# A change to a kernel

A Trainium2 kernel in raw Bass. Each change is traced through the code before it is run; then its result is given, and at the end why.

## The inputs

From the reference program:

~~~python
D_MODEL = 1024
BATCH = 1
SEQ = 1024
DEPTH = 1
N_META = 16
GLA_WIDTH = D_MODEL // 2
GLA_HEADS = 4
GLA_DV = GLA_WIDTH // GLA_HEADS
GLA_DK = GLA_DV // 2
GLA_QK = GLA_HEADS * GLA_DK
GATE_RANK = 16
GATE_NORM = 16.0
CHUNK = 64
SUB = 16
CONV_CH = D_MODEL - GLA_WIDTH
CONV_K = 3
D_FF = 4 * D_MODEL
EPS = 1e-6
PROJ_SIZES = (GLA_QK, GLA_QK, GLA_WIDTH, GLA_WIDTH, GATE_RANK, CONV_CH, CONV_CH, CONV_CH)
PROJ_WIDTH = 2 * GLA_QK + 2 * GLA_WIDTH + GATE_RANK + 3 * CONV_CH
_first_inputs = first_inputs
_narrow_inputs = first_inputs
HEAD_DIM = 64
W_FOX = (D_MODEL * 3 // 8) // HEAD_DIM * HEAD_DIM
N_HEADS_FOX = W_FOX // HEAD_DIM
CONV_CH_2 = D_MODEL // 4
W_DIL = D_MODEL - W_FOX - CONV_CH_2
N_HEADS_DIL = W_DIL // HEAD_DIM
DILATION_PAIRS = ((128, 1), (512, 4), (2048, 16))
CONV_K_2 = 31
FFN_CONV_K = 3
D_FF_2 = ((8 * D_MODEL // 3 + 127) // 128) * 128
Q_BLOCK = 128
OFF_QA = 0
OFF_KA = OFF_QA + W_FOX
OFF_VA = OFF_KA + W_FOX
OFF_FA = OFF_VA + W_FOX
def setup_inputs(seed=0):
    out = dict(first_inputs(seed))
    for name, value in second_inputs(seed + 1).items():
        if name != "x":
            out[name + "_2"] = value
    for name, value in third_inputs(seed + 2).items():
        if name != "x":
            out[name + "_3"] = value
    return out
def setup_inputs(seed=0):
    import zlib
    import numpy as np
    out = dict(_drawn_inputs(seed))
    spreads = {}
    factors = {'norm1_pre_3': 3.638, 'norm1_post_3': 3.91, 'b_pool_3': 3.636}
    for name, (base, spread) in spreads.items():
        noise = np.random.default_rng([zlib.crc32(name.encode()), seed]).standard_normal(out[name].shape)
        drawn = base * np.exp(spread * noise) if base else spread * noise
        out[name] = jnp.asarray(drawn.astype(out[name].dtype))
    for name, factor in factors.items():
        out[name] = (out[name] * factor).astype(out[name].dtype)
    return out
~~~

## The kernel

This version passes the check below. Parts that the changes do not touch are left out, as marked.

~~~python
from contextlib import ExitStack
import numpy as np
import concourse.bass as bass
from concourse import mybir
F = mybir.dt.float32
R = mybir.dt.float32r
BF = mybir.dt.bfloat16
U8 = mybir.dt.uint8
ALU = mybir.AluOpType
ACT = mybir.ActivationFunctionType
AX = mybir.AxisListType
MUL, ADD, SUB, MAX, MIN = ALU.mult, ALU.add, ALU.subtract, ALU.max, ALU.min
P = 128
S = 1024
NMETA = 16
# ... lines 16 to 26 stand in the diff
          or n >= 18 and (n - 18) % 12 in range(1, 7) or n == 61]
assert len(EARLY) + len(ROW_AT) == 44
# ... lines 29 to 33 left out
    at = 0
# ... lines 35 to 45 left out
        self.sem, self.step, self.n, self.at = sem, step, 0, {}
    def inc(self, *names):
        self.n += self.step
        for name in names:
            assert self.at.get(name, self.n) == self.n, name
            self.at[name] = self.n
        return self.sem, self.step
# ... lines 53 to 59 left out
    def wait_ge(self, sem, value):
        if value > self.passed.get(sem.name, 0):
            self.passed[sem.name] = value
            self.e.wait_ge(sem, value)
# ... lines 64 to 72 left out
def v3(ap, n):
    return ap.rearrange("p (a b) -> p a b", a=n)
def half(hf):
    return slice(512 * hf, 512 * hf + 512)
# ... lines 77 to 82 left out
    def mlp(up, dn, name_up, name_dn, sizes, pairs=False, aux=(), aux_at=()):
# ... lines 84 to 193 left out
def build(nc, d, out):
    ctx = ExitStack()
    with ctx:
# ... lines 197 to 199 left out
        XO, HO = base, base + 32768
        GO = HO + 65536
        WO = GO + 65536
        RO = WO + 24576
        TO = RO + 4096
        CO = TO + 12288
        def at(name, off, shape, dt=F):
            return nc.alloc_sbuf_tensor_at(name, list(shape), dt, offset=off)
# ... lines 208 to 216 left out
        X = at("X", XO, [P, 8, S])
        HH, HL = at("HH", HO, [P, 8, S], R), at("HL", HO + 32768, [P, 8, S], R)
        GH, GL = at("GH", GO, [P, 8, S], R), at("GL", GO + 32768, [P, 8, S], R)
        raw = [at(f"raw{i}", WO + 4096 * i, [P, 1024]) for i in range(4)]
        wlo = [at(f"wlo{i}", WO + 4096 * i, [P, 1024], R) for i in range(4)]
        whi = [at(f"whi{i}", WO + 16384 + 4096 * i, [P, 1024], R) for i in range(2)]
        RT = at("RT", RO, [P, S])
        T = [at(f"T{i}", TO + 4096 * i, [P, S]) for i in range(3)]
        ps = [ctx.enter_context(nc.psum_tensor(f"ps{i}", [P, 1024], F)) for i in range(3)]
        misc = ctx.enter_context(nc.psum_tensor("ps3", [P, 1024], F))
# ... lines 227 to 246 left out
        pbias, lz, gains = (at("pbias", meta_at, [P, 48]), at("lz", meta_at + 192, [P, 16]),
# ... lines 248 to 283 left out
        FM, SRD = at("FM", HO + 15 * 4096 + 3456, [P, 2, 4, 2]), at("SRD", HO + 15 * 4096 + 3520, [P, 8])
        SRF = at("SRF", HO + 15 * 4096 + 3552, [P, 8])
# ... lines 286 to 324 left out
        msc = nc.dram_tensor("msc", (S, 36), F, kind="Internal").ap()
        csc = nc.dram_tensor("csc", (6, S), F, kind="Internal").ap()
        wl = stream(d)
# ... lines 328 to 336 stand in the diff
        OL = {p: at(f"OL{p}", OAT[p] + 8192, [P, 4, 512], R) for p in OAT}
        OF = {p: at(f"OF{p}", OAT[p] + 8192, [P, 4, 512]) for p in OAT}
        AR = [T[1], RT, T[2]]
        TB = [HF[:, 2:4, half(1)], v3(T[1][:], 2), v3(T[2][:], 2), v3(T[0][:], 2)]
        hsc = nc.dram_tensor("hsc", (32, P, S), F, kind="Internal").ap()
# ... lines 342 to 353 stand in the diff
        def raw_of(name):
            n = int(np.prod(wl[widx[name]][1].shape[1:]))
            return raw[widx[name] % 4][:, 0:n]
        def pair_of(t, n):
            return (f"{t}{2 * n}", f"{t}{2 * n + 1}")
        def part(t, n, p):
            a, b = pair_of(t, n)
            if p in ("p5", "p6", "p3"):
                i = ("p5", "p6", "p3").index(p) + 3 * (n % 2)
                return (HXF[:, i, half(1)], HH[:, i, half(1)]) if i < 4 else (HF[:, i - 4, half(1)], HL[:, i - 4, half(1)])
# ... lines 364 to 381 stand in the diff
                return None
            return FIRST[g + 1] + j, j, g % 2
# ... lines 384 to 395 left out
        slot = {}
# ... lines 397 to 432 left out
        def at_of(name):
            return ac(name) if name in ac.at else dv(name)
        def either(name):
            return po(name) if name in po.at else dv(name)
# ... lines 437 to 455 left out
        def tensor(e):
# ... lines 457 to 482 left out
            def begin(name, hi, lo, toks, nk, k0=0, m=P, ks=None, between=None):
# ... lines 484 to 489 left out
                def step(n):
# ... lines 491 to 499 left out
                    for tok in toks(k0 + k):
                        q.wait_ge(*tok)
# ... lines 502 to 506 left out
                        i = e.matmul(o_[0:m, half(hf)], wlo_[k], hi[k0 + k][:, half(hf)], start=False, stop=last)
                    if last:
# ... lines 509 to 515 stand in the diff
                step = begin(name, hi, lo, toks, nk, **more)
                for n in range(nk):
                    step(n)
            def halves(names, hi, lo, toks, nk, k0=0, between=None, along=False):
                parts = []
                for hf in range(2):
                    order = [(n, k) for k in range(nk) for n in range(len(names))] if along else [(n, k) for n in range(len(names)) for k in range(nk)]
                    for n, k in order:
                        if n == len(parts):
                            parts.append((take(names[n]),) + weights(names[n], nk))
                            q.wait_ge(*po("lo " + names[n]))
                        o_, whi_, wlo_ = parts[n]
                        if between:
                            between(names[n], hf, k)
                        for tok in toks(k0 + k, hf):
                            q.wait_ge(*tok)
                        e.matmul(o_[:, half(hf)], whi_[k], hi[k0 + k][:, half(hf)], start=k == 0, stop=False)
                        e.matmul(o_[:, half(hf)], whi_[k], lo[k0 + k][:, half(hf)], start=False, stop=False)
                        i = e.matmul(o_[:, half(hf)], wlo_[k], hi[k0 + k][:, half(hf)], start=False, stop=k == nk - 1)
                        if k == nk - 1:
                            i.then_inc(*pe.inc(names[n] if hf else names[n] + " h0"))
            def fast(t, n):
                bx, bz, by, bw = corners(t, n)
                bank = {"p1": bx, "p2": bx, "p5": bz, "p3": bz, "p6": by, "p7": by, "p4": bw}
                for j, p in enumerate(PARTS):
                    q.wait_ge(*po(f"{t}lo {n} {p}"))
                    if p == "p2":
                        q.wait_ge(*ac(f"{t}s {n}"))
                    elif p == "p7":
# ... lines 545 to 555 stand in the diff
                        e.matmul(bank[p], wh[:, blk(k)], lo, start=False, stop=False, skip_group_check=True)
                        i = e.matmul(bank[p], wl_[:, blk(k)], hi, start=False, stop=k == 3, skip_group_check=True)
                    freed_ = {"p2": pair_of(t, n)[:1], "p7": pair_of(t, n)[1:]}.get(p, ())
                    i.then_inc(*pe.inc(f"{t}{n} {p}", *freed_))
# ... lines 560 to 566 stand in the diff
                job(f"{DN[t]}{g}_{j}", hhs if g % 2 else ghs, hls if g % 2 else gls, lambda k: [either(f"{DN[t]}l {FIRST[g] + k}")], SIZES[g])
            def sums_half(n, hf, at_, *tok):
                for t in tok:
                    q.wait_ge(*t)
                for b in range(4):
                    i = e.matmul(misc[:, at_ + b:at_ + b + 1], T[2][:, blk(4 * hf + b)], ones[:, 0:1], start=(b == 0), stop=True, skip_group_check=True)
                i.then_inc(*pe.inc(f"{n} ss{hf}"))
            def spread_half(n, hf, o_, *tok):
                for t in tok:
                    q.wait_ge(*t)
                for b in range(4 * hf, 4 * hf + 4):
                    i = e.transpose(o_[:, blk(b)], rms[:, 8 + b:9 + b].broadcast_to([P, P]), ident[:])
                i.then_inc(*pe.inc(f"{n} sp{hf}"))
# ... lines 580 to 639 left out
            hhs, hls = [HH[:, k, :] for k in range(8)], [HL[:, k, :] for k in range(8)]
            ghs, gls = [GH[:, k, :] for k in range(8)], [GL[:, k, :] for k in range(8)]
# ... lines 642 to 645 left out
            def h1(k):
# ... lines 647 to 923 left out
            def side(x):
# ... lines 925 to 948 left out
                else:
                    r_, tok = (SRD, dv("rd r")) if x[0] == "rd" else (SRF, dv(f"rf r{x[1]}"))
# ... lines 951 to 1003 left out
            for n, (what, g, j) in enumerate(mlp_plan("fup", "fdn", SIZES2)):
                if what == "up":
# ... lines 1006 to 1010 left out
                    job(f"fupb{m}", hhs, hls, lambda k: [dv(f"hl4 {k}")], 8,
                        between=None if m else lambda k: k == 5 and spread_misc("n4 sp", one, dv("n4 r1")))
# ... lines 1013 to 1071 left out
            def next_norm(name, hf, k):
                if (name, hf, k) == ("fa1_0", 0, 3):
                    sums_half("nm", 1, 512, dv("nm acc7 h1"), ac("nm sd h0"))
                elif (name, hf, k) == ("fa1_0", 0, 6):
# ... lines 1076 to 1095 stand in the diff
                for b in range(4):
                    i = e.matmul(misc[:, 512 + b:513 + b], t_[:, blk(4 + b)], ones[:, 0:1], start=(b == n_ == 0), stop=True, skip_group_check=True)
            i.then_inc(*pe.inc("nf ss1"))
            spread_half("nf", 1, misc, dv("nf r1 h1"))
        def scalar(e):
# ... lines 1101 to 1104 left out
            def highs(upto):
                while todo and widx[todo[0]] <= upto:
                    name = todo.pop(0)
                    q.wait_ge(*dma[f"w{widx[name] % 4}"](name))
# ... lines 1109 to 1116 stand in the diff
                        q.wait_ge(*pe(f"{t}15 p3"))
                    elif name in ("fdn0_6", "fupa6"):
                        q.wait_ge(*pe("fdn0_3" if name == "fdn0_6" else "fdn0_4"))
                    elif ridx[name] >= 2:
                        q.wait_ge(*pe(ring[ridx[name] - 2]))
                    e.activation(whi_of(name), v3(raw_of(name), 2) if name in SPLIT else raw_of(name), ACT.Copy).then_inc(*ac.inc("hi " + name))
            def behind(name):
                highs(widx[name] + 2)
            def square(n, k, x, *tok):
                for t in tok:
                    q.wait_ge(*t)
                if k == 0:
                    e.activation(T[2][:], x, ACT.Square).then_inc(*ac.inc(f"{n} sq0"))
                else:
                    if k > 2:
                        q.wait_ge(*either(f"{n} acc{k - 2}"))
                    e.activation(T[(k - 1) % 2][:], x, ACT.Square).then_inc(*ac.inc(f"{n} sq{k}"))
            def square_off(n, k, x):
                if k > 1:
                    q.wait_ge(*dv(f"{n} accb{k - 1}"))
                e.activation(ps[slot[n + " sq"]][:] if k else T[2][:], x, ACT.Square).then_inc(*ac.inc(f"{n} sq{k}"))
            def root(n, width, double=False):
                q.wait_ge(*pe(n + (" ssb" if double else " ss")))
                e.activation(rms[:, 0:8], misc[:, 512:520], ACT.Sqrt, scale=1.0 / width, bias=epsc[:]).then_inc(*ac.inc(n + " sd"))
                if double:
                    q.wait_ge(*dv(n + " s2"))
                    e.activation(rms[:, 16:24], rms[:, 16:24], ACT.Sqrt, scale=1.0 / width, bias=epsc[:]).then_inc(*ac.inc(n + " sd2"))
# ... lines 1144 to 1148 left out
            def meta_rows(name):
# ... lines 1150 to 1154 left out
                e.activation(x, misc[0:2 * NMETA, 0:x.shape[1]], ACT.Copy).then_inc(*ac.inc(name + " mt"))
            def meta_out(name, dst, *tok):
# ... lines 1157 to 1159 left out
                e.activation(dst, misc[0:dst.shape[0], 512:512 + dst.shape[1]], ACT.Copy).then_inc(*ac.inc(name + " meta"))
            def logsig(n, zs, bias, o_abs, *tok):
# ... lines 1162 to 1165 left out
                e.activation(o_abs, o_abs, ACT.Exp, scale=-1.0).then_inc(*ac.inc(n + " exp"))
# ... lines 1167 to 1171 left out
            def high(n, x, dst, *tok, scale=1.0):
                for t in tok:
                    q.wait_ge(*t)
                e.activation(dst, x, ACT.Copy, scale=scale).then_inc(*ac.inc(n))
            def operands1(t, g):
                for i in range(4):
                    high(f"{t}o5f {i}", OF["p5"][:, i, :], OF["p5"][:, i, :], dv(f"{t}o5d {i}"), scale=g(i))
                for i in range(4):
                    q.wait_ge(*ac(f"{t}o5f {i}"))
                    high(f"{t}o5h {i}", OF["p5"][:, i, :], OH["p5"][:, i, :])
            def operands2(t, i):
# ... lines 1183 to 1189 stand in the diff
                elif p == "p4":
                    q.wait_ge(*dma[f"w{widx[b] % 4}"](b))
# ... lines 1192 to 1209 stand in the diff
                    e.activation(x, x, ACT.Relu, bias=bias(f)).then_inc(*ac.inc(f"{t}r{f}"))
                    q.wait_ge(*ac.now())
                e.activation(x, x, ACT.Square).then_inc(*ac.inc(f"{t}sq {f}"))
            def high_down(t, f, k, up):
# ... lines 1214 to 1230 stand in the diff
                        elif (n, j) == (15, 4):
                            for k in range(8):
                                q.wait_ge(*pe(f"{t}15 p4" if k < 4 else f"{t}15 p7"))
                                high_down(t, k, k, 0)
                highs(following(t, 0))
                fast_square(t, 15, 1, bias)
                fast_square(t, 15, 0, bias)
# ... lines 1238 to 1243 stand in the diff
                    high_down(t, *next_tile(n)[:2], 1 - next_tile(n)[2])
            highs(0)
            q.wait_ge(*dv("tm"))
            e.activation(HM[:, :, 0, :], TM[:], ACT.Copy).then_inc(*ac.inc("hmh"))
            q.wait_ge(*dma["meta"]("meta"))
            highs(1)
            for n in range(2):
                e.activation(SQM[:, :, n, :], XM[:], ACT.Square).then_inc(*ac.inc("sqm" if n else "sqm0"))
            q.wait_ge(*pe("meta ss"))
            e.activation(st[0:2 * NMETA, 0:1], misc[0:2 * NMETA, 0:1], ACT.Sqrt, scale=1.0 / 1024, bias=epsc[0:2 * NMETA, :]).then_inc(*ac.inc("meta sd"))
# ... lines 1254 to 1638 left out
            def mixed(m, hf=None):
# ... lines 1640 to 1642 left out
                q.wait_ge(*pe(f"wo3{m} h0" if hf == 0 else f"wo3{m}"))
# ... lines 1644 to 1646 left out
                e.activation(t[:, h], o_, ACT.Square).then_inc(*ac.inc(f"nm sq{m}{tag}"))
                e.activation(MIX[:, m, h], o_, ACT.Copy, scale=gains[:, 8 + m:9 + m]).then_inc(*ac.inc(f"mix{m}{tag}", *([] if hf == 0 else [f"free wo3{m}"])))
            def root_half(n, hf, at_):
                q.wait_ge(*pe(f"{n} ss{hf}"))
                e.activation(rms[:, 4 * hf:4 * hf + 4], misc[:, at_:at_ + 4], ACT.Sqrt, scale=1.0 / 1024, bias=epsc[:]).then_inc(*ac.inc(f"{n} sd h{hf}"))
# ... lines 1652 to 1665 left out
            for hf in range(2):
                h = half(hf)
                for k in range(8):
                    high(f"hh6 {k} {hf}", X[:, k, h], HH[:, k, h], either(f"x6 {k} {hf}"), pe("wo37"), scale=gains[:, 16 + k:17 + k])
                    if (k, hf) == (1, 0):
                        mixed(7, 1)
# ... lines 1672 to 1677 stand in the diff
                    if k == 0:
                        q.wait_ge(*pe(f"nm ss{hf}"))
                    elif k > 2:
                        q.wait_ge(*either(f"nx acc{k - 2} h{hf}"))
# ... lines 1682 to 1705 stand in the diff
                down("fa1_", n)
                if g == 0:
                    q.wait_ge(*pe(f"fa2_0_{j}"))
                    q.wait_ge(*dma[f"x{j}"]("spill2"))
                    q.wait_ge(*dv("nx acc7 h1"))
                    e.activation(X[:, j, :], ps[slot[f"fa2_0_{j}"]][:], ACT.Copy).then_inc(*ac.inc(f"fa2_ x0 {j}", f"free fa2_0_{j}"))
                elif g == 4 and 0 < j < 6:
                    on_last7(j - 1)
            for hf in range(2):
                h = half(hf)
                for m in (5, 6, 7):
                    q.wait_ge(*dv(f"fa2_ x4 {m} h{hf}"))
                    q.wait_ge(*dv(f"nf acc{m - 2}" if m < 7 else f"nf acc5 h{hf}"))
                    e.activation(T[(m - 1) % 2][:, h], X[:, m, h], ACT.Square).then_inc(*ac.inc(f"nf sq{m} h{hf}"))
                    e.activation(X[:, m, h], X[:, m, h], ACT.Copy, scale=gains[:, 24 + m:25 + m]).then_inc(*ac.inc(f"xg {m} h{hf}"))
                root_half("nf", hf, 512)
        def vector(e):
            q = Waits(e)
            def tt(o, a, b, op, *names):
                e.tensor_tensor(o, a, b, op).then_inc(*dv.inc(*names))
            def stt(o, a, s_, b, op0, op1, *names):
                e.scalar_tensor_tensor(out=o, in0=a, scalar=s_, in1=b, op0=op0, op1=op1).then_inc(*dv.inc(*names))
            def copy(o, a, *names):
                e.tensor_copy(o, a).then_inc(*dv.inc(*names))
            def by_rt(g, dst, *names):
                q.wait_ge(*pe(g))
                e.tensor_tensor(dst, ps[slot[g]][:], RT[:], MUL).then_inc(*dv.inc("free " + g, *names))
            def low(n, x, g, hi, dst):
                q.wait_ge(*ac(n.replace("hl", "hh")))
                e.scalar_tensor_tensor(out=dst, in0=x, scalar=g, in1=hi.bitcast(F), op0=MUL, op1=SUB).then_inc(*dv.inc(n))
# ... lines 1736 to 1751 left out
            def factors(n, double=False):
                s1, r1, s2_, r2, r12 = (rms[:, 8 * i:8 * i + 8] for i in range(5))
# ... lines 1754 to 1935 left out
            def operands1(t):
                for i in range(4):
                    tt(OF["p5"][:, i, :], X[:, i, half(1)], X[:, i, half(0)], SUB, f"{t}o5d {i}")
            def operands2(t, i, g):
                x = X[:, i + 4, :]
                q.wait_ge(*ac(f"{t}o5f {i}"))
                stt(OF["p6"][:, i, :], x[:, half(1)], g(i + 4), OF["p5"][:, i, :], MUL, SUB, f"{t}o6f {i}")
# ... lines 1943 to 1965 stand in the diff
                tt(b1, b1, a1, SUB, f"{t}s7 {n}")
                q.wait_ge(*dv(f"{t}s5 {n}"))
                tt(s2, s1, a1, SUB, f"{t}s6 {n}")
                q.wait_ge(*dv.now())
                tt(s3, a2, s2, SUB, f"{t}s3 {n}")
            def finish(o, x, hf, bias, *names):
                if bias:
                    tt(o, x, RT[:, half(hf)], MUL, *names)
                else:
# ... lines 1975 to 1985 stand in the diff
                    q.wait_ge(*dv.now())
                    tt(hb[:, 1, :], hb[:, 0, :], bz, ADD, f"{t}c22a {n}")
# ... lines 1988 to 1995 left out
                elif p == "p3":
                    tt(ha[:, 1, :], ha[:, 1, :], bz, ADD, f"{t}c12a {n}", *([f"free {t} xz"] if n == 15 else []))
                    q.wait_ge(*dv.now())
                    finish(ha[:, 1, :], ha[:, 1, :], 1, bias, f"{t}c12 {n}")
            def low_down(t, k):
# ... lines 2001 to 2007 stand in the diff
                    fast_step(t, n, "p7", bias)
                    if n == 15:
                        low_down(t, 1)
# ... lines 2011 to 2020 stand in the diff
                if m:
# ... lines 2022 to 2047 left out
                return col("norm_mlp", k)
            q.wait_ge(*pe("wo7"))
# ... lines 2050 to 2058 stand in the diff
                    fast_sums("up", 2)
                drain("up", f, False)
# ... lines 2061 to 2461 left out
            def fc_gain(k):
                return gains[:, 16 + k:17 + k]
            for k in range(8):
# ... lines 2465 to 2482 stand in the diff
                q.wait_ge(*(dv(f"fa2_ x{g - 1} {j}") if g > 1 else first_copy_x(j)))
                if n < 37:
# ... lines 2485 to 2487 left out
            def last_x(m, hf):
                h = half(hf)
                name = f"fa2_4_{m}"
                q.wait_ge(*pe(name if hf else name + " h0"))
                q.wait_ge(*dv(f"fa2_ x3 {m}"))
                tt(X[:, m, h], ps[slot[name]][:, h], X[:, m, h], ADD, f"fa2_ x4 {m} h{hf}")
            def outputs(hf, *ks):
                h = half(hf)
                q.wait_ge(*pe(f"nf sp{hf}"))
# ... lines 2497 to 2523 left out
        def gpsimd(e):
# ... lines 2525 to 2528 left out
            def lows(upto):
                while todo and widx[todo[0]] <= upto:
                    name = todo.pop(0)
                    q.wait_ge(*ac("hi " + name))
                    if name in SPLIT:
                        e.tensor_tensor(v3(wlo_of(name), 2), v3(raw_of(name), 2), whi_of(name).bitcast(F), SUB).then_inc(*po.inc("lo " + name))
                        continue
                    e.tensor_tensor(wlo_of(name), raw_of(name), whi_of(name).bitcast(F), SUB).then_inc(*po.inc("lo " + name))
            def behind(name):
                lows(widx[name] + 2)
            def tt(o, a, b, op, *names):
                e.tensor_tensor(o, a, b, op).then_inc(*po.inc(*names))
# ... lines 2541 to 2545 left out
            def low(n, x, hi, dst, tok):
                q.wait_ge(*tok)
                tt(dst, x, hi.bitcast(F), SUB, n)
# ... lines 2549 to 2559 left out
            e.memset(v3(T[2][:], 8)[:, :, 0:1], 0.0).then_inc(*po.inc("keep"))
# ... lines 2561 to 2580 left out
            def row_tile(name, vec, *tok):
                w_ = raw_of(name).rearrange("p (k m) -> p k m", k=8)
                q.wait_ge(*dma[f"w{widx[name] % 4}"](name))
# ... lines 2584 to 2595 stand in the diff
                    q.wait_ge(*dv(f"{t}s6 {n}"))
                elif p in ("p2", "p6"):
# ... lines 2598 to 2605 stand in the diff
                    low(f"{DN[t]}l {k}", GF[:, k, :], GH[:, k, :], GL[:, k, :], ac(f"{DN[t]}h {k}"))
# ... lines 2607 to 2622 stand in the diff
                down("up", n)
            behind("gg0")
# ... lines 2625 to 2718 left out
            for n in (1, 3, 5, 7):
                q.wait_ge(*dv(f"mixn {n} 0"))
# ... lines 2721 to 2732 stand in the diff
            for hf in range(2):
# ... lines 2734 to 2738 left out
        def sync(e):
# ... lines 2740 to 2816 left out
            def spill(t, f, x, *tok):
                for k in tok:
                    q.wait_ge(*k)
                load(f"h{f % 4}", v3(hsc[f], 2), x, f"{t}h {f}")
            def reload(t, f, k, up, *tok):
                for x in tok:
                    q.wait_ge(*x)
# ... lines 2824 to 2849 stand in the diff
                if f in (0, 2):
                    q.wait_ge(*dma["h1" if f == 0 else "h2"]("uph 29" if f == 0 else "uph 30"))
# ... lines 2852 to 2855 left out
            for n in range(40):
                if n > 32:
                    q.wait_ge(*dv(f"dn x4 {n - 33}"))
# ... lines 2859 to 2863 left out
            q.wait_ge(*dv("dn x4 7"))
# ... lines 2865 to 2943 left out
        (pe, ac, dv, po), dma = counts(Draft)
# ... lines 2945 to 2947 left out
        (pe, ac, dv, po), dma = counts(Count)
# ... lines 2949 to 3073 left out
~~~

## The check

Each version is built for the chip and then run in the instruction-level simulator with its race detector on. The run must end, and the outputs must be finite and agree with the reference within bounds. A version can fail by a data race, a semaphore race, a deadlock, NaN or inf, wrong values, a read of memory that it has not written, or a refusal by the build. The simulator fills memory that was never written with NaN and refuses most reads of bytes that still belong to an earlier tile.

## Change 1, to the kernel above

~~~diff
--- before.py
+++ after.py
@@ -16,11 +16,13 @@
 EPS = 1e-6
 FF2 = 2816
 NPAIR = FF2 // 128
-ADAS = [[2 * n, 2 * n + 1] if n < 24 else [] for n in range(40)]
+ADAS = [[2 * n, 2 * n + 1] if n < 8 else [n + 8] if n < 24 else [2 * n - 16, 2 * n - 15] if n < 32 else [] for n in range(40)]
+assert sum(ADAS, []) == list(range(48))
 PARTS = ("p1", "p5", "p6", "p4", "p7", "p2", "p3")
 DN = {"up": "dn", "fa1_": "fa2_"}
-SIZES, FIRST = [8, 8, 8, 4, 4], [0, 8, 16, 24, 28]
-FAST = {f"{t}{f}" for t in DN for f in range(4, 32)}
+SIZES, FIRST = [8, 4, 4, 8, 8], [0, 8, 12, 16, 24]
+ORD = {"up": 2, "fa1_": 3}
+FAST = {f"{t}{f}" for t in DN for f in range(2 * ORD[t], 32)}
 SPLIT = ("dn0_0", "fa2_0_0")
 EARLY = ("qa1", "qa2", "ka0", "ka1")
 ROW_AT = [n for n in range(2, 62) if n < 5 or 14 <= n < 53 and (n - 14) % 12 < 3
@@ -328,9 +330,10 @@
         widx = {name: i for i, (name, ap, sp_) in enumerate(wl)}
         cut = [name for name, ap, sp_ in wl if sp_ and name not in FAST]
         cidx = {name: i for i, name in enumerate(cut)}
-        ring = [name for name in cut if name != "fa1_1" and name not in SPLIT]
+        ring = [name for name in cut if name not in ("fa1_1", "fa1_3", "fa2_4_7") and name not in SPLIT]
         ridx = {name: i for i, name in enumerate(ring)}
         WX = at("WX", RO, [P, 1024], R)
+        WY = at("WY", GO + 16384, [P, 1024], R)
         HXF, HF, GF = unit("HXF", HO, 0, [P, 8, S]), unit("HF", HO, 8, [P, 8, S]), unit("GF", GO, 8, [P, 8, S])
         OAT = {"p4": GO, "p7": GO + 16384, "p5": GO + 32768, "p6": GO + 49152}
         OH = {p: at(f"OH{p}", OAT[p], [P, 4, 512], R) for p in OAT}
@@ -342,12 +345,12 @@
         def whi_of(name):
             n = int(np.prod(wl[widx[name]][1].shape[1:]))
             if name == "fa2_4_7":
-                return whi[ridx[name] % 2][:, n:2 * n]
+                return HL[:, 0, :]
             if name == "fdn0_6":
                 return whi[ridx["fdn0_5"] % 2][:, n:2 * n]
             if name in SPLIT:
                 return HH[:, 0:2, half(1)]
-            return (WX if name == "fa1_1" else whi[ridx[name] % 2])[:, 0:n]
+            return (WX if name == "fa1_1" else WY if name == "fa1_3" else whi[ridx[name] % 2])[:, 0:n]
         def wlo_of(name):
             n = int(np.prod(wl[widx[name]][1].shape[1:]))
             return wlo[widx[name] % 4][:, 0:n]
@@ -364,18 +367,29 @@
             name, h = {"p1": (a, 0), "p2": (a, 1), "p7": (b, 0), "p4": (b, 1)}[p]
             return raw_of(name)[:, half(h)], wlo_of(name)[:, half(h)]
         def wh_of(t, w):
-            return at_whi[(ridx[f"{t}2"] + w % 4 // 2) % 2][w % 2]
+            return at_whi[(ridx[WAS[t][0]] + w % 4 // 2) % 2][w % 2]
         at_whi = [[whi[i][:, half(h)] for h in range(2)] for i in range(2)]
         def operand(p, k):
             if p in OAT:
                 return OH[p][:, k, :], OL[p][:, k, :]
             k, h = {"p1": (k, 0), "p2": (k + 4, 0), "p3": (k + 4, 1)}[p]
             return HH[:, k, half(h)], HL[:, k, half(h)]
+        WAS = {t: [f"{t}{f}" for f in range(2 * ORD[t]) if f"{t}{f}" in ridx][-2:] for t in DN}
         def corners(t, n):
             xz, yw = ps[slot[t + " xz"]], ps[slot[t + " yw"]]
             return xz[:, half(0)], xz[:, half(1)], yw[:, half(0)], yw[:, half(1)]
-        def hidden(n):
-            return TB[2 * (n % 2)], TB[2 * (n % 2) + 1]
+        def hidden(t, n):
+            i = (n - ORD[t]) % 2
+            return TB[2 * i], TB[2 * i + 1]
+        def earlier(t, n, hf):
+            m = ORD[t]
+            if n > m + 1:
+                return 2 * n - 4 + hf
+            return None if (n, hf) == (m, 0) else max(f for f in range(2 * m) if f % 3 == {(m, 1): 1, (m + 1, 0): 2, (m + 1, 1): 0}[n, hf])
+        def last_tx(t):
+            return dma["h0" if ORD[t] == 2 else "h2"](f"{t}h 28" if ORD[t] == 2 else f"{t}h 30")
+        def spilled(t, f):
+            return dma[f"h{f % 4}"](f"{t}h {f}")
         def next_tile(n):
             g, j = divmod(n, 8)
             if g == 4 or j >= SIZES[g + 1]:
@@ -509,7 +523,7 @@
                         i.then_inc(*pe.inc(name))
                     elif (name, n) == ("zu3", 3):
                         i.then_inc(*pe.inc("zu3 late"))
-                    elif n == 3 and name in ("up3", "fa1_3"):
+                    elif n == 3 and name in [pair_of(t, ORD[t] - 1)[1] for t in DN]:
                         i.then_inc(*pe.inc(name + " half"))
                 return step
             def job(name, hi, lo, toks, nk, **more):
@@ -545,11 +559,11 @@
                         q.wait_ge(*dv(f"{t}u2 {n}"))
                     elif p == "p3":
                         q.wait_ge(*dv(f"{t}c22a {n}"))
-                    elif n > 2:
+                    elif n > ORD[t]:
                         q.wait_ge(*dv({"p1": f"{t}c11 {n - 1}", "p5": f"{t}c12a {n - 1}", "p6": f"{t}u3 {n - 1}", "p4": f"{t}c21a {n - 1}"}[p]))
-                    wh, wl_ = wh_of(t, 7 * (n - 2) + j), part(t, n, p)[1]
+                    wh, wl_ = wh_of(t, 7 * (n - ORD[t]) + j), part(t, n, p)[1]
                     for k in range(4):
-                        if n == 2 and p in OAT:
+                        if n == ORD[t] and p in OAT:
                             q.wait_ge(*either(f"{t}o{p[1]}l {k}"))
                         hi, lo = operand(p, k)
                         e.matmul(bank[p], wh[:, blk(k)], hi, start=k == 0 and p not in ("p2", "p7", "p3"), stop=False, skip_group_check=True)
@@ -560,7 +574,7 @@
             def fast_all(t):
                 take(t + " xz")
                 take(t + " yw")
-                for n in range(2, 16):
+                for n in range(ORD[t], 16):
                     fast(t, n)
             def down(t, n):
                 g, j = divmod(n, 8)
@@ -1076,20 +1090,22 @@
                     spread_half("nm", 1, misc, dv("nm r1 h1"))
                 elif (name, hf, k) == ("fa1_0", 1, 4):
                     sums_half("nx", 0, 0, dv("nx acc7 h0"), dv("mixn 7 0"))
+                elif (name, hf, k) == ("fa1_1", 1, 7):
+                    sums_half("nx", 1, 512, dv("nx acc7 h1"), dv("mixn 7 1"))
             halves(["fa1_0", "fa1_1", "fa1_2"], hhs, hls, lambda k, hf: [dv(f"hl6 {k} {hf}")], 8, between=next_norm, along=True)
-            sums_half("nx", 1, 512, dv("nx acc7 h1"), dv("mixn 7 1"))
             spread_half("nx", 0, misc, dv("nx r1 h0"))
-            spread_half("nx", 1, misc, dv("nx r1 h1"))
             def tail(name, hf, k):
                 if (name, hf, k) == ("fa2_4_6", 1, 0):
                     sums_half("nf", 0, 512, dv("nf acc7 h0"))
-                elif (name, hf, k) == ("fa2_4_6", 1, 1):
+                elif (name, hf, k) == ("fa2_4_6", 1, 2):
                     spread_half("nf", 0, misc, dv("nf r1 h0"))
-            job("fa1_3", hhs, hls, lambda k: [], 8)
+            job("fa1_3", hhs, hls, lambda k: [], 8, between=lambda k: k == 2 and spread_half("nx", 1, misc, dv("nx r1 h1")))
+            for f in range(4, 2 * ORD["fa1_"]):
+                job(f"fa1_{f}", hhs, hls, lambda k: [], 8)
             fast_all("fa1_")
             for n in range(37):
                 down("fa1_", n)
-            halves(["fa2_4_5", "fa2_4_6", "fa2_4_7"], ghs, gls, lambda k, hf: [either(f"fa2_l {FIRST[4] + k}")], 4, between=tail)
+            halves(["fa2_4_5", "fa2_4_6", "fa2_4_7"], ghs, gls, lambda k, hf: [either(f"fa2_l {FIRST[4] + k}")], 8, between=tail)
             q.wait_ge(*ac("nf sd h0"))
             for n_, (t_, tok) in enumerate(((T[2], dv("nf acc5 h1")), (T[1], ac("nf sq6 h1")), (T[0], ac("nf sq7 h1")))):
                 q.wait_ge(*tok)
@@ -1109,8 +1125,10 @@
                     t = "up" if name[:2] == "dn" else "fa1_"
                     if name == "fa1_1":
                         q.wait_ge(*dv("zu3"))
+                    elif name == "fa1_3":
+                        q.wait_ge(*pe("sp3"))
                     elif name == "fa2_4_7":
-                        q.wait_ge(*pe("fa2_4_3"))
+                        q.wait_ge(*pe("fa2_3_7"))
                     elif name in SPLIT:
                         q.wait_ge(*pe(f"{t}14 p6"))
                     elif name in ("dn0_1", "dn0_2", "fa2_0_1", "fa2_0_2"):
@@ -1183,7 +1201,7 @@
                 for p in ("p6", "p4", "p7"):
                     high(f"{t}o{p[1]}h {i}", OF[p][:, i, :], OH[p][:, i, :], dv(f"{t}o{p[1]}f {i}"))
             def fast_hi(t, w):
-                n, p = w // 7 + 2, PARTS[w % 7]
+                n, p = w // 7 + ORD[t], PARTS[w % 7]
                 a, b = pair_of(t, n)
                 if p in ("p1", "p2"):
                     q.wait_ge(*dma[f"w{widx[a] % 4}"](a))
@@ -1192,18 +1210,16 @@
                 else:
                     q.wait_ge(*dv(f"{t}s{p[1]} {n}"))
                 if w > 3:
-                    q.wait_ge(*pe(f"{t}{(w - 4) // 7 + 2} {PARTS[(w - 4) % 7]}"))
+                    q.wait_ge(*pe(f"{t}{(w - 4) // 7 + ORD[t]} {PARTS[(w - 4) % 7]}"))
                 else:
-                    q.wait_ge(*pe(f"{t}2" if w < 2 else f"{t}3"))
+                    q.wait_ge(*pe(WAS[t][w // 2]))
                 e.activation(wh_of(t, w), part(t, n, p)[0], ACT.Copy).then_inc(*ac.inc(f"{t}hi {n} {p}"))
-            def spilled(t, f):
-                return dma[f"h{f % 4}"](f"{t}h {f}")
             def fast_s(t, n):
                 q.wait_ge(*pe(f"{t}{n} p1"))
-                q.wait_ge(*spilled(t, 2 * n - 3))
-                e.activation(hidden(n)[1][:, 1, :], corners(t, n)[0], ACT.Copy).then_inc(*ac.inc(f"{t}s {n}"))
+                q.wait_ge(*spilled(t, earlier(t, n, 1)))
+                e.activation(hidden(t, n)[1][:, 1, :], corners(t, n)[0], ACT.Copy).then_inc(*ac.inc(f"{t}s {n}"))
             def fast_square(t, n, hf, bias):
-                x, f = hidden(n)[hf], 2 * n + hf
+                x, f = hidden(t, n)[hf], 2 * n + hf
                 q.wait_ge(*dv(f"{t}c21 {n}" if hf else f"{t}c12 {n}"))
                 q.wait_ge(*dv(f"{t}c22 {n}" if hf else f"{t}c11 {n}"))
                 if bias:
@@ -1214,17 +1230,18 @@
                 x, o = (HF, HH) if up else (GF, GH)
                 high(f"{DN[t]}h {f}", x[:, k, :], o[:, k, :], dma[f"hr{k if up else 8 + k}"](f"{t}hr {f}"))
             def fast_all(t, bias=None):
-                for w in range(4):
+                for w in range(2 if bias else 0, 4):
                     fast_hi(t, w)
-                for n in range(2, 16):
+                m = ORD[t]
+                for n in range(m, 16):
                     for j in range(7):
-                        if 0 < 7 * (n - 2) + j < 95:
-                            fast_hi(t, 7 * (n - 2) + j + 3)
-                        if n > 2 and j == 0:
+                        if 0 < 7 * (n - m) + j < 7 * (16 - m) - 3:
+                            fast_hi(t, 7 * (n - m) + j + 3)
+                        if n > m and j == 0:
                             fast_square(t, n - 1, 1, bias)
                         elif j == 1:
                             fast_s(t, n)
-                            if n > 2:
+                            if n > m:
                                 fast_square(t, n - 1, 0, bias)
                         if (n, j) == (15, 1):
                             highs(following(t, -1))
@@ -1238,6 +1255,8 @@
             def down(t, n):
                 if n < 39:
                     highs(following(t, n))
+                elif t == "up":
+                    highs(widx["gg0"])
                 if next_tile(n):
                     if n == 0:
                         q.wait_ge(*pe(f"{DN[t]}0_0"))
@@ -1672,6 +1691,8 @@
                         highs(widx["fa1_2"])
                     elif (k, hf) == (5, 0):
                         root_half("nm", 1, 512)
+                    elif (k, hf) == (7, 0):
+                        highs(widx["fa1_3"])
                     elif (k, hf) == (7, 1):
                         root_half("nx", 0, 0)
                     t = T[(k - 1) % 2] if k else T[2]
@@ -1682,24 +1703,49 @@
                     else:
                         q.wait_ge(*dv(f"nm acc7 h{hf}"))
                     e.activation(t[:, h], X[:, k, h], ACT.Square).then_inc(*ac.inc(f"nx sq{k} h{hf}"))
-            operands1("fa1_", lambda i: gains[:, 16 + i:17 + i])
+            q.wait_ge(*pe("fa1_0"))
+            q.wait_ge(*dv("nx acc7 h1"))
+            e.activation(T[0][:], ps[slot["fa1_0"]][:], ACT.Copy).then_inc(*ac.inc("fa1_c0", "free fa1_0"))
+            root_half("nx", 1, 512)
             for i in range(4):
-                operands2("fa1_", i)
-            highs(widx["fa1_3"])
-            root_half("nx", 1, 512)
+                high(f"fa1_o5f {i}", OF["p5"][:, i, :], OF["p5"][:, i, :], dv(f"fa1_o5d {i}"), scale=gains[:, 16 + i:17 + i])
             for hf in range(2):
                 q.wait_ge(*pe(f"nx sp{hf}"))
+                if hf == 0:
+                    q.wait_ge(*pe("fa1_1"))
                 e.activation(RT[:, half(hf)], misc[:, half(hf)], ACT.Copy).then_inc(*ac.inc("nx rt" if hf else "nx rt0"))
             def on_last7(m):
-                square("nf", m, X[:, m, :], dv(f"fa2_ x4 {m}"), *([spilled("fa1_", f) for f in (29, 30, 31)] if m == 0 else []))
+                square("nf", m, X[:, m, :], dv(f"fa2_ x4 {m}"), *([spilled("fa1_", f) for f in (28, 29, 30, 31)] if m == 0 else []))
                 e.activation(X[:, m, :], X[:, m, :], ACT.Copy, scale=gains[:, 24 + m:25 + m]).then_inc(*ac.inc(f"xg {m}"))
             def relu(f):
                 q.wait_ge(*dv(f"fa1_t{f}"))
                 e.activation(T[f % 3][:], T[f % 3][:], ACT.Relu, bias=bias7(f)).then_inc(*ac.inc(f"fa1_r{f}"))
             def bias7(f):
                 return pbias[:, 12 + f:13 + f]
-            for f in range(4):
+            def fa1_square(f):
+                q.wait_ge(*ac(f"fa1_r{f}"))
+                e.activation(T[f % 3][:], T[f % 3][:], ACT.Square).then_inc(*ac.inc(f"fa1_s{f}"))
+            for f in range(3):
                 relu(f)
+                fa1_square(f)
+                high(f"fa1_o5h {f}", OF["p5"][:, f, :], OH["p5"][:, f, :])
+            high("fa1_o5h 3", OF["p5"][:, 3, :], OH["p5"][:, 3, :])
+            highs(widx["fa1_4"])
+            for i in range(4):
+                high(f"fa1_o6h {i}", OF["p6"][:, i, :], OH["p6"][:, i, :], dv(f"fa1_o6f {i}"))
+            relu(3)
+            fa1_square(3)
+            highs(widx["fa1_5"])
+            for i in range(4):
+                high(f"fa1_o4h {i}", OF["p4"][:, i, :], OH["p4"][:, i, :], dv(f"fa1_o4f {i}"))
+            relu(4)
+            fa1_square(4)
+            for w in range(2):
+                fast_hi("fa1_", w)
+            for i in range(4):
+                high(f"fa1_o7h {i}", OF["p7"][:, i, :], OH["p7"][:, i, :], dv(f"fa1_o7f {i}"))
+            relu(5)
+            fa1_square(5)
             fast_all("fa1_", bias7)
             for n in range(40):
                 g, j = divmod(n, 8)
@@ -1943,23 +1989,30 @@
                 q.wait_ge(*dv.now())
                 stt(OF["p4"][:, i, :], x[:, half(0)], g(i + 4), OF["p6"][:, i, :], MUL, SUB, f"{t}o4f {i}")
                 stt(OF["p7"][:, i, :], X[:, i, half(0)], g(i), OF["p6"][:, i, :], MUL, SUB, f"{t}o7f {i}")
+            def operand_lows(t, i):
+                for p, tok in (("p5", f"{t}o6f {i}"), ("p6", f"{t}o7f {i}"), ("p4", f"{t}o4f {i}"), ("p7", f"{t}o7f {i}")):
+                    q.wait_ge(*dv(tok))
+                    q.wait_ge(*ac(f"{t}o{p[1]}h {i}"))
+                    tt(OL[p][:, i, :], OF[p][:, i, :], OH[p][:, i, :].bitcast(F), SUB, f"{t}o{p[1]}l {i}")
             def drain(t, f, bias):
                 x = T[f % 3]
                 q.wait_ge(*pe(f"{t}{f}"))
                 if f > 2:
-                    q.wait_ge(*dma[f"h{f - 3}"](f"{t}h {f - 3}"))
-                if bias:
+                    q.wait_ge(*spilled(t, f - 3))
+                if bias and f == 0:
+                    q.wait_ge(*ac("fa1_c0"))
+                    tt(x[:], x[:], RT[:], MUL, "fa1_t0")
+                elif bias:
                     tt(x[:], ps[slot[f"{t}{f}"]][:], RT[:], MUL, f"{t}t{f}", f"free {t}{f}")
-                    q.wait_ge(*ac(f"{t}r{f}"))
                 else:
                     stt(x[:], ps[slot[f"{t}{f}"]][:], 0.0, RT[:], MAX, MUL, f"{t}t{f}", f"free {t}{f}")
                     q.wait_ge(*dv.now())
-                tt(x[:], x[:], x[:], MUL, f"{t}s{f}")
+                    tt(x[:], x[:], x[:], MUL, f"{t}s{f}")
             def fast_sums(t, n):
                 a, b = pair_of(t, n)
                 q.wait_ge(*dma[f"w{widx[a] % 4}"](a))
                 q.wait_ge(*dma[f"w{widx[b] % 4}"](b))
-                q.wait_ge(*pe(f"{t}{n - 2} p3" if n > 3 else f"{t}3 half"))
+                q.wait_ge(*pe(f"{t}{n - 2} p3" if n > ORD[t] + 1 else pair_of(t, ORD[t] - 1)[1] + " half"))
                 a1, a2, b1, b2 = raw_of(a)[:, half(0)], raw_of(a)[:, half(1)], raw_of(b)[:, half(0)], raw_of(b)[:, half(1)]
                 s1, s2, s3 = (part(t, n, p)[0] for p in ("p5", "p6", "p3"))
                 tt(s1, b1, b2, ADD, f"{t}s5 {n}")
@@ -1975,11 +2028,12 @@
                     stt(o, x, 0.0, RT[:, half(hf)], MAX, MUL, *names)
             def fast_step(t, n, p, bias):
                 bx, bz, by, bw = corners(t, n)
-                ha, hb = hidden(n)
+                ha, hb = hidden(t, n)
                 q.wait_ge(*pe(f"{t}{n} {p}"))
                 if p == "p6":
                     q.wait_ge(*ac(f"{t}s {n}"))
-                    q.wait_ge(*dma[f"h{2 * (n % 2)}"](f"{t}h {2 * n - 4}"))
+                    if n > ORD[t]:
+                        q.wait_ge(*spilled(t, earlier(t, n, 0)))
                     tt(ha[:, 1, :], hb[:, 1, :], by, ADD, f"{t}u2 {n}")
                 elif p == "p7":
                     tt(hb[:, 0, :], hb[:, 1, :], by, ADD, f"{t}u3 {n}")
@@ -2001,7 +2055,7 @@
                 q.wait_ge(*ac(f"{DN[t]}h {k}"))
                 tt(GL[:, k, :], GF[:, k, :], GH[:, k, :].bitcast(F), SUB, f"{DN[t]}l {k}")
             def fast_all(t, bias=False):
-                for n in range(2, 16):
+                for n in range(ORD[t], 16):
                     if n < 15:
                         fast_sums(t, n + 1)
                     fast_step(t, n, "p6", bias)
@@ -2011,10 +2065,10 @@
                     fast_step(t, n, "p2", bias)
                     if n == 15:
                         low_down(t, 3)
+                        low_down(t, 5)
+                        low_down(t, 7)
                     fast_step(t, n, "p4", bias)
                     fast_step(t, n, "p3", bias)
-                low_down(t, 5)
-                low_down(t, 7)
             for m in range(8):
                 q.wait_ge(*dma[f"x{m}"]("load2"))
                 to_x(f"wo{m}", m, f"x2 {m}")
@@ -2050,9 +2104,13 @@
             operands1("up")
             operands2("up", 0, mlp_gain)
             operands2("up", 1, mlp_gain)
+            operand_lows("up", 0)
             factors("n2")
             operands2("up", 2, mlp_gain)
+            operand_lows("up", 1)
             operands2("up", 3, mlp_gain)
+            operand_lows("up", 2)
+            operand_lows("up", 3)
             q.wait_ge(*ac("n2 rt"))
             for f in range(4):
                 if f == 3:
@@ -2465,18 +2523,43 @@
                 q.wait_ge(*at_x6(k))
             q.wait_ge(*pe("wo37"))
             operands1("fa1_")
-            for i in range(4):
-                operands2("fa1_", i, fc_gain)
             factors_half("nx", 1)
             def on_last7(m):
                 square_sum("nf", m)
             def first_copy_x(j):
                 return ac(f"fa2_ x0 {j}")
+            def fresh(p, i):
+                if p == "p6":
+                    q.wait_ge(*ac(f"fa1_o5f {i}"))
+                    stt(OF["p6"][:, i, :], X[:, i + 4, half(1)], fc_gain(i + 4), OF["p5"][:, i, :], MUL, SUB, f"fa1_o6f {i}")
+                    return
+                q.wait_ge(*dv(f"fa1_o6f {i}"))
+                x, g = (X[:, i + 4, half(0)], fc_gain(i + 4)) if p == "p4" else (X[:, i, half(0)], fc_gain(i))
+                stt(OF[p][:, i, :], x, g, OF["p6"][:, i, :], MUL, SUB, f"fa1_o{p[1]}f {i}")
+            def fresh_low(p, i):
+                q.wait_ge(*dv({"p5": f"fa1_o6f {i}", "p6": f"fa1_o7f {i}", "p4": f"fa1_o4f {i}", "p7": f"fa1_o7f {i}"}[p]))
+                q.wait_ge(*ac(f"fa1_o{p[1]}h {i}"))
+                tt(OL[p][:, i, :], OF[p][:, i, :], OH[p][:, i, :].bitcast(F), SUB, f"fa1_o{p[1]}l {i}")
+            for i in range(4):
+                fresh("p6", i)
             q.wait_ge(*ac("nx rt"))
-            for f in range(4):
-                if f == 3:
-                    fast_sums("fa1_", 2)
+            for f in range(3):
                 drain("fa1_", f, True)
+            for i in range(4):
+                fresh_low("p5", i)
+            for i in range(4):
+                fresh("p4", i)
+            drain("fa1_", 3, True)
+            for i in range(4):
+                fresh("p7", i)
+                fresh_low("p6", i)
+            drain("fa1_", 4, True)
+            for i in range(4):
+                fresh_low("p4", i)
+            fast_sums("fa1_", 3)
+            drain("fa1_", 5, True)
+            for i in range(4):
+                fresh_low("p7", i)
             fast_all("fa1_", True)
             for n in range(8, 40):
                 g, j = divmod(n, 8)
@@ -2584,12 +2667,8 @@
                 for t in tok:
                     q.wait_ge(*t)
                 tt(w_, w_, vec.unsqueeze(2).broadcast_to([P, 8, P]), MUL, name)
-            def operand_lows(t, i):
-                for p, tok in (("p5", f"{t}o6f {i}"), ("p6", f"{t}o7f {i}"), ("p4", f"{t}o4f {i}"), ("p7", f"{t}o7f {i}")):
-                    q.wait_ge(*dv(tok))
-                    low(f"{t}o{p[1]}l {i}", OF[p][:, i, :], OH[p][:, i, :], OL[p][:, i, :], ac(f"{t}o{p[1]}h {i}"))
             def fast_lo(t, w):
-                n, p = w // 7 + 2, PARTS[w % 7]
+                n, p = w // 7 + ORD[t], PARTS[w % 7]
                 x, o = part(t, n, p)
                 q.wait_ge(*ac(f"{t}hi {n} {p}"))
                 if p in ("p1", "p4", "p5"):
@@ -2598,8 +2677,9 @@
                     q.wait_ge(*dv(f"{t}s3 {n}"))
                 e.tensor_tensor(o, x, wh_of(t, w).bitcast(F), SUB).then_inc(*po.inc(f"{t}lo {n} {p}"))
             def fast_all(t):
-                for w in range(98):
-                    if w == 95:
+                m = 7 * (16 - ORD[t])
+                for w in range(m):
+                    if w == m - 3:
                         lows(following(t, -1))
                     fast_lo(t, w)
                 for k in (0, 2, 4, 6):
@@ -2607,16 +2687,13 @@
             def down(t, n):
                 if n < 39:
                     lows(following(t, n))
+                elif t == "up":
+                    lows(widx["gg0"])
                 if next_tile(n):
                     f, k, to_g = next_tile(n)
                     x, h, o = (GF, GH, GL) if to_g else (HF, HH, HL)
                     low(f"{DN[t]}l {f}", x[:, k, :], h[:, k, :], o[:, k, :], ac(f"{DN[t]}h {f}"))
             lows(widx["up1"])
-            operand_lows("up", 0)
-            operand_lows("up", 1)
-            lows(widx["up2"])
-            operand_lows("up", 2)
-            operand_lows("up", 3)
             lows(widx["up3"])
             fast_all("up")
             for n in range(40):
@@ -2721,12 +2798,12 @@
                 tt(X[:, n, half(0)], X[:, n, half(0)], MIX[:, n, half(0)], ADD, f"x6 {n} 0")
                 if n == 1:
                     lows(widx["fa1_2"])
+                elif n == 7:
+                    lows(widx["fa1_3"])
             for n in (1, 3, 5, 7):
                 q.wait_ge(*dv(f"mixn {n} 1"))
                 tt(X[:, n, half(1)], X[:, n, half(1)], MIX[:, n, half(1)], ADD, f"x6 {n} 1")
-            for i in range(4):
-                operand_lows("fa1_", i)
-            lows(widx["fa1_3"])
+            lows(widx[pair_of("fa1_", ORD["fa1_"] - 1)[1]])
             fast_all("fa1_")
             for n in range(40):
                 down("fa1_", n)
@@ -2824,26 +2901,27 @@
                 q.wait_ge(*dma[f"h{f % 4}"](f"{t}h {f}"))
                 load(f"hr{k if up else 8 + k}", (HF if up else GF)[:, k, :], hsc[f], f"{t}hr {f}")
             def fast_all(t):
-                for f in range(4):
+                m = 2 * ORD[t]
+                for f in range(m):
                     behind(f"{t}{f}")
                     if f:
-                        spill(t, f - 1, v3(T[f - 1][:], 2), dv(f"{t}s{f - 1}"))
-                spill(t, 3, v3(T[0][:], 2), dv(f"{t}s3"))
-                for n in range(2, 16):
+                        spill(t, f - 1, v3(T[(f - 1) % 3][:], 2), at_of(f"{t}s{f - 1}"))
+                spill(t, m - 1, v3(T[(m - 1) % 3][:], 2), at_of(f"{t}s{m - 1}"))
+                for n in range(ORD[t], 16):
                     loads(widx[f"{t}0"] + 2 * n + 4)
                     loads(widx[f"{t}0"] + 2 * n + 5)
-                    spill(t, 2 * n + 1, hidden(n)[1], ac(f"{t}sq {2 * n + 1}"))
+                    spill(t, 2 * n + 1, hidden(t, n)[1], ac(f"{t}sq {2 * n + 1}"))
                     if n == 14:
                         for k in range(4):
                             reload(t, k, k, 0, pe(f"{t}15 p5"))
-                    spill(t, 2 * n, hidden(n)[0], ac(f"{t}sq {2 * n}"))
+                    spill(t, 2 * n, hidden(t, n)[0], ac(f"{t}sq {2 * n}"))
                     if n == 14:
                         for k in range(4, 8):
                             reload(t, k, k, 0, pe(f"{t}15 p6"))
             def down(t, n):
                 if next_tile(n):
                     f, k, to_g = next_tile(n)
-                    reload(t, f, k, 1 - to_g, pe(f"{t}15 p3"), dma["h0"](f"{t}h 28"), *([pe(f"{DN[t]}{n // 8 - 1}_7")] if n > 7 else []))
+                    reload(t, f, k, 1 - to_g, pe(f"{t}15 p3"), last_tx(t), *([pe(f"{DN[t]}{n // 8 - 1}_7")] if n > 7 else []))
                 behind("{}{}_{}".format(DN[t], *divmod(n, 8)))
             def row_load(f):
                 q.wait_ge(*dv("red ada%d" % (f - 3) if f > 2 else "upc12 15"))
~~~

### Trace

1. Hunks in order.
 - ADAS is re-dealt over tiles, with an assert that it covers 0..47. SIZES/FIRST become [8,4,4,8,8]/[0,8,12,16,24]. ORD gives 2 ordinary pairs for `up` and 3 for `fa1_`; FAST starts at 4 and 6.
 - `ring` loses fa1_3 and fa2_4_7. WY is placed at GO+16384, and fa2_4_7's high weights go to HL[:,0,:].
 - `wh_of`, WAS, `hidden`, `earlier`, `last_tx` and `spilled` are parameterised by t.
 - Tensor: loops from ORD, fa1_4/fa1_5 as ordinary jobs, nx sums and spread moved into fa1_1 and fa1_3, last group of 8.
 - Scalar: new waits for fa1_3 and fa2_4_7, fa1_0 copied into T[0], relu and square on scalar, operands interleaved.
 - Vector: operand lows, `fresh`, drains 0..5.
 - Pool: operand lows removed, loops from ORD.
 - Sync: spills 0..2·ORD−1, then the fast spills.

2. ADAS: n<8 gives 0..15; 8..23 gives 16..31; 24..31 gives 32..47. The assert holds. The groups start at 0, 8, 12, 16, 24 and end at 32, so every hidden tile is covered.

3. Does WY collide with OH["p7"], which also starts at GO+16384? WY is written by "hi fa1_3" inside the (7,0) trip, after `high("hh6 7 0"...)` has waited for `pe("wo37")`. OH["p7"] is written by `fa1_o7h`, which follows `relu(4)`; that waits `fa1_t4`, hence pe fa1_4, issued after fa1_3's matmuls, and matmuls complete in order. OF["p7"] starts 8192 bytes above. These two uses are ordered. Where MIX lies is left out.

4. HL[:,0,:] for fa2_4_7: group 3 is odd and reads HH/HL, and `q.wait_ge(*pe("fa2_3_7"))` ends that use. Group 4 reads G, and `next_tile` returns None there, so no hidden tile is reloaded into H. Its 8 blocks need 1024 columns, which the row holds.

5. High-weight ring for fa1_: with 1 and 3 taken out, the sequence is 0, 2, 4, 5. WAS is [fa1_4, fa1_5]. w=0,1 use fa1_4's buffer after `pe(WAS[t][0])`; w=2,3 use fa1_5's after its token. There are 7·13=91 parts. Scalar issues w=0,1 early, 2,3 at the start of `fast_all`, then x+3 for x=1..87, ending at 90. Pool runs 0..90. The counts agree.

6. Can the early `fast_hi("fa1_",1)` deadlock? It waits `fa1_s5 3`. Vector reaches `fast_sums("fa1_",3)` after drain 4 and the p4 lows, whose highs scalar issued before `relu(4)`. The sums need "fa1_5 half", whose highs scalar issued before `relu(3)`. fa1_5 needs a free PSUM slot, which drain 2 should give. No cycle appears in the printed lines.

7. Parts for n=3 land in HH[:,3], HL[:,0] and HL[:,1], half 1; n=4 uses HH[:,0..2]. fa1_5 may still be running, but the half token comes after k=3, so rows 0..3 have been read. That is ordered.

8. T buffers. c0 writes T[0] after `dv("nx acc7 h1")`, and sq7 used T[0], so it has been consumed. Drain 2 writes T[2] after "nx rt", which follows the ones-matmul reads. Ordinary f uses T[f%3].
 - `earlier` for m=3: (3,0) None; (3,1) 4 for T[1]; (4,0) 5 for T[2]; (4,1) 3 for T[0]; after that 2n−4+hf.
 - The data reuse therefore has a named wait in each case.

9. The spill semaphores are a separate question. Each spill goes to `h{f % 4}`, so spills f and f+4 share one. Is f complete before f+4 is issued?
 - `up`, h3: spills 3 and 7. `fast_s("up",3)` waits `spilled(earlier)=3` before copying tile 7's data, and sq 7 depends on that. Ordered.
 - `fa1_`, h0: spills 0, 4, 8. Drain 3 waits 0 before s4; `fast_s(3)` waits 4 before sq 8. Ordered.
 - h1: 1, 5, 9. Drain 4 waits 1; p6 of n=4 waits 5. Ordered.
 - h2: 2, 6. Drain 5 waits 2. Ordered.
 - h3: 3, 7. Drains stop at f=5 and so wait only for 0, 1, 2. Tile 7 is (n=3, hf=1); its buffer T[1] waits for spill 4, on h0. The wait for 3 is `spilled(t, earlier(t,4,1))` in `fast_s(4)`.

10. Order on scalar at n=4: j=0 runs `fast_square(t, 3, 1, bias)`, which increments "fa1_sq 7". j=1 runs `fast_s(t,4)`, which waits for "fa1_h 3". Sync's `spill(t, 7, hidden(t,3)[1], ac("fa1_sq 7"))` can thus be issued before anything has waited for spill 3. The printed `spill` waits only for its tokens. The inputs of sq 7 (c21 3, c22 3, `fa1_s 3`) come from pe 3 and from spill 4, not from a wait for spill 3's own value. Both spills come from SP, but the Trainium skill's page on DMA says completion is not FIFO per issuing engine, and that two DMAs in flight on one semaphore can fill each other's count. If spill 3 is still in flight then, the wait for spill 3's value on h3 could be met partly by spill 7's increments, after which `fast_s(4)` would overwrite T[0], spill 3's source.

11. Could a left-out line order them? The body of `load` is left out. The explicit completion waits on h1 and h2 in `row_load` and on `h{f%4}` in `reload` suggest that it adds none, though that is not proof. `loads(...)` for n=3 concern weight slots, and its body is also left out.

12. Remaining places. `last_tx("fa1_")` is h 30, whose source is TB[0] in HF, the region being reloaded; correct. For n=15 the T buffer is T[1] (31), and n=14 uses T[2] and T[0] (28, 29); `on_last7` waits for all four. The nx spread into misc's upper bank waits for "nx r1 h1", which follows the read of the sums. The final `halves` uses 8 blocks from FIRST[4]=24, which agrees.

13. Weighing: operands, ring and PSUM uses close. One chain likely does not. h3 receives spill 3 and spill 7 with no completion wait on h3 between them in the printed code, and a wait on h3 follows. In practice spill 3 is much earlier, so values would likely be right; a detector going by ordering should report the semaphore. A data race on T[0] is its consequence and ranks behind. The forecast is a semaphore race, with the unseen `load` helper as the main doubt.

Verdict before the run: it fails with a semaphore race (chance of passing: 27 in 100).

### Result

The version passed the check. It also gave the right result on a Trainium2 chip.

## Why change 1 passed

A near version deadlocked:

~~~text
DeadlockException: Deadlock detected!
simulate(): machine quiescent with 55 timeline(s) still parked — deadlock:
  core 0 I-1114: parked on SemWait { wait: SyncWait { sync_type: semaphore, id: 101, ant_name: Some("act_done"), wait_mode: sem_ge_imm, wait_value: Some(1109), wait_reg: None }, receive_overhead_ns: 0 }
  core 0 I-23655: parked on SemWait { wait: SyncWait { sync_type: semaphore, id: 103, ant_name: Some("pool_done"), wait_mode: sem_ge_imm, wait_value: Some(502), wait_reg: None }, receive_overhead_ns: 29 }
~~~

From that version to this one:

~~~diff
--- before.py
+++ after.py
@@ -1692,4 +1692,6 @@
                     elif (k, hf) == (5, 0):
                         root_half("nm", 1, 512)
+                    elif (k, hf) == (7, 0):
+                        highs(widx["fa1_3"])
                     elif (k, hf) == (7, 1):
                         root_half("nx", 0, 0)
@@ -2797,4 +2799,6 @@
                 if n == 1:
                     lows(widx["fa1_2"])
+                elif n == 7:
+                    lows(widx["fa1_3"])
             for n in (1, 3, 5, 7):
                 q.wait_ge(*dv(f"mixn {n} 1"))
~~~

The riskiest place is the new `spread_half("nx", 1, ...)` inside the `fa1_3` job at `k == 2`. Scalar waits for it with `q.wait_ge(*pe(f"nx sp{hf}"))` at hf=1. That spread can be issued only after the job has begun, so fa1_3's high and low weights must be ready first.

Here `highs(widx["fa1_3"])` at `(7, 0)` comes before that wait on Scalar, and its own `pe("sp3")` is not from the fa1_3 job. Pool's `lows(widx["fa1_3"])` at `n == 7` then follows.

Without the Scalar line, the next printed call covering fa1_3 is `highs(widx["fa1_4"])`, after "nx rt". Scalar waits for the spread, Tensor for "lo fa1_3", Pool for "hi fa1_3", and Scalar never reaches the copy. The message fits: likely Sync is parked on act_done 1109 and Tensor on pool_done 502, though it names neither engine nor token.

The Scalar line breaks the cycle. The Pool line makes the low weights earlier; without it, the later `lows(widx[pair_of(...)[1]])` would probably serve (not run). The rule, from the code: a producer must not sit, in its engine's program order, behind a wait that needs its product.

The trace in hindsight. Step 6 tested only `fast_hi("fa1_",1)` for a deadlock, and step 12 checked the spread only against its sums. Step 6 also misplaced a line: Scalar issues `highs(widx["fa1_5"])` after `relu(3)` and `fa1_square(3)`, not before `relu(3)`. It still stands before `relu(4)` and the early `fast_hi`, so that slip makes no cycle. No step followed Scalar's `pe("nx sp1")` back to `between=lambda k: k == 2 and spread_half(...)` and on to "hi fa1_3". The printed order of `highs` and the "nx rt" loop would have shown both the danger and its guard.

Steps 9, 10 and 13 forecast a race on h3 between `fa1_` spills 3 and 7. The printed lines do lack a wait for spill 3's own value between them, and `earlier` gives 3 only for (4, 1). Step 11 then took the unprinted `load` to add no wait, on the strength of waits elsewhere. The run reported no semaphore race. What likely orders the pair is the wait of `fast_s(3)` for spill 4, which Sync issues after spill 3 on the same queue and, with 128 partitions each, over the same 16 engines: the DMA page says an engine's increment lands only after every earlier write from that engine.

To carry over. When work is moved into the `between` hook of a matmul job, list everything that job needs before the hook. Check that each engine waiting for the hook's result has already issued its share of those inputs.
